# A change to a kernel

A Trainium2 kernel in raw Bass. Each change is traced through the code before it is run; then its result is given, and at the end why.

## The inputs

From the reference program:

~~~python
D_MODEL = 1024
BATCH = 1
SEQ = 128
DEPTH = 2
DEC_BATCH = 1
DEC_SEQ = 512
PAST_LEN = 128
GRID_W = 64
N_HEADS = 8
N_KV_HEADS = 2
HEAD_DIM = 64
ROPE_AXIS_DIM = HEAD_DIM // 2
ROPE_THETA = 10000.0
Q_BLOCK = 128
D_ATTN = N_HEADS * HEAD_DIM
D_KV = N_KV_HEADS * HEAD_DIM
CHUNK = 128
N_SGU_GROUPS = 4
SGU_GROUP_DIM = 64
D_SGU = N_SGU_GROUPS * SGU_GROUP_DIM
CONV_WIDTH = 3
N_CONV_GROUPS = 4
D_CONV = 256
D_MIX = D_ATTN + D_SGU + D_CONV
D_IN = D_ATTN + 2 * D_KV + 2 * D_SGU + 3 * D_CONV
N_EXPERT_GROUPS = 4
EXPERTS_PER_GROUP = 4
N_EXPERTS = N_EXPERT_GROUPS * EXPERTS_PER_GROUP
TOP_K_IN_GROUP = 2
D_EXPERT = 256
EPS = 1e-6
kernel_name = 'hybrid_diffusion_parallel_heads_step'
_drawn_inputs = setup_inputs
def setup_inputs(seed: int = 0) -> dict:
    key = jax.random.key(seed)
    ks = jax.random.split(key, 32)
    f32 = jnp.float32
    def nrm(k, shape, scale):
        return jax.random.normal(k, shape, f32) * scale
    def gain(k, shape):
        return 1.0 + 0.02 * jax.random.normal(k, shape, f32)
    D = D_MODEL
    return {
        'x_prompt': nrm(ks[0], (BATCH, SEQ, D), 1.0),
        'x_sample': nrm(ks[1], (DEC_BATCH, DEC_SEQ, D), 1.0),
        'cache_k': nrm(ks[2], (DEC_BATCH, DEPTH, PAST_LEN, N_KV_HEADS, HEAD_DIM), 1.0),
        'cache_v': nrm(ks[3], (DEC_BATCH, DEPTH, PAST_LEN, N_KV_HEADS, HEAD_DIM), 0.5),
        'c': nrm(ks[4], (DEC_BATCH, D), 1.0),
        'c_ctx': nrm(ks[5], (D,), 1.0),
        'w_ada': nrm(ks[6], (DEPTH, D, 6 * D), 0.5 * D ** -0.5),
        'b_ada': nrm(ks[7], (DEPTH, 6 * D), 0.02),
        'norm1': gain(ks[8], (DEPTH, D)),
        'w_in': nrm(ks[9], (DEPTH, D, D_IN), D ** -0.5),
        'q_norm': gain(ks[10], (DEPTH, HEAD_DIM)),
        'k_norm': gain(ks[11], (DEPTH, HEAD_DIM)),
        'sgu_w': nrm(ks[12], (DEPTH, N_SGU_GROUPS, CHUNK, CHUNK), CHUNK ** -0.5),
        'sgu_b': gain(ks[13], (DEPTH, N_SGU_GROUPS, CHUNK)),
        'conv_w': nrm(ks[14], (DEPTH, CONV_WIDTH, D_CONV), CONV_WIDTH ** -0.5),
        'out_norm': gain(ks[15], (DEPTH, D_MIX)),
        'w_out': nrm(ks[16], (DEPTH, D_MIX, D), D_MIX ** -0.5),
        'norm2': gain(ks[17], (DEPTH, D)),
        'router_g_w': nrm(ks[18], (DEPTH, D, N_EXPERT_GROUPS), D ** -0.5),
        'router_g_b': nrm(ks[19], (DEPTH, N_EXPERT_GROUPS), 0.01),
        'router_e_w': nrm(ks[20], (DEPTH, N_EXPERT_GROUPS, D, EXPERTS_PER_GROUP), D ** -0.5),
        'router_e_b': nrm(ks[21], (DEPTH, N_EXPERT_GROUPS, EXPERTS_PER_GROUP), 0.01),
        'moe_w1': nrm(ks[22], (DEPTH, N_EXPERTS, D, D_EXPERT), D ** -0.5),
        'moe_w3': nrm(ks[23], (DEPTH, N_EXPERTS, D, D_EXPERT), D ** -0.5),
        'moe_w2': nrm(ks[24], (DEPTH, N_EXPERTS, D_EXPERT, D), D_EXPERT ** -0.5),
        'final_norm': gain(ks[25], (D,)),
    }
def setup_inputs(seed=0):
    import zlib
    import numpy as np
    out = dict(_drawn_inputs(seed))
    spreads = {}
    factors = {'cache_k': 3.337,
     'cache_v': 2.776,
     'norm1': 2.748,
     'q_norm': 8.0,
     'sgu_b': 8.0,
     'out_norm': 3.333,
     'norm2': 4.001,
     'router_g_b': 7.496,
     'router_e_b': 8.0,
     'final_norm': 2.801}
    for name, (base, spread) in spreads.items():
        noise = np.random.default_rng([zlib.crc32(name.encode()), seed]).standard_normal(out[name].shape)
        drawn = base * np.exp(spread * noise) if base else spread * noise
        out[name] = __import__('jax').numpy.asarray(drawn.astype(out[name].dtype))
    for name, factor in factors.items():
        out[name] = (out[name] * factor).astype(out[name].dtype)
    return out
~~~

## The kernel

This version passes the check below. Parts that the changes do not touch are left out, as marked.

~~~python
from contextlib import ExitStack
import concourse.bass as bass
from concourse import mybir
P = 128
D = 1024
DEPTH = 2
NT = 5
NLT = 4
CTX = 4
TOK = NT * P
KD = D // P
NH, NKV, HD = 8, 2, 64
D_IN = 2048
NG, NE, EPG = 4, 16, 4
# ... lines 15 to 17 left out
N = 512
RAWS = 4
# ... lines 20 to 22 left out
MAXB = PAIRS // P + NE
LB = MAXB
# ... lines 25 to 35 left out
STREAM, START = [("ada", 0, n) for n in range(8)], [0]
for _l in range(DEPTH):
    STREAM += [("w", _l, n) for n in range(8)] + [("ada", _l, n) for n in range(8, 24)] + [("w", _l, n) for n in range(8, 12)]
    if _l + 1 < DEPTH:
        STREAM += [("ada", _l + 1, n) for n in range(8)]
# ... lines 41 to 47 stand in the diff
    "sq": 2 * NT, "ssqk": 2 * NT, "rqk": 2 * NT, "kv_raw": NT, "sv_raw": NT, "q_final": NT, "k_final": NT,
    "z_done": NT, "shifted": 64, "tap2": 1, "conv_done": 1, "sgT_psum": 1, "sgT_ready": 1, "sgu_psum": 4, "sgu_done": 4,
# ... lines 50 to 52 left out
    "attn_done": 2 * NT, "ss3": 3 * NT, "rstd3": NT, "mrg_ready": 3 * NT, "mT_psum": KD, "mT_hi": 2 * KD, "mT_lo": 2 * KD,
    "gate1_row": 32, "scale2_row": 32, "shift2_row": 32, "gate2_row": 32, "oproj_psum": 2 * NT, "oproj": 2 * NT,
# ... lines 55 to 58 left out
def f32(ap):
    return ap.bitcast(F32)
def build(nc, I, O):
    with ExitStack() as ctx:
# ... lines 63 to 65 left out
        def sem(name):
            if name not in sems:
                sems[name] = ctx.enter_context(nc.semaphore(name))
            return sems[name]
# ... lines 70 to 79 left out
        ident = sb("ident", [P, P])
        iota = sb("iota", [P, P])
        ones = sb("ones", [P, P], BF16)
# ... lines 83 to 87 left out
        piece, bpiece = misc[0:2, 0:N], misc[0:2, N:2 * N]
# ... lines 89 to 94 left out
        modc = sb("modc", [P, 16, 2])
# ... lines 96 to 106 left out
        ps = ctx.enter_context(nc.psum_tensor("ps", [P, 8, 512], F32))
        actHk = actH[:, :].rearrange("p (k t) -> p k t", k=KD)
        actLk = actL[:, :].rearrange("p (k t) -> p k t", k=KD)
# ... lines 110 to 116 left out
        xTH = actH[:, 0:1024].rearrange("p (k n) -> p k n", k=KD)
        xTL = actL[:, 0:1024].rearrange("p (k n) -> p k n", k=KD)
        hTH = actH[:, 1024:1280].rearrange("p (k n) -> p k n", k=2)
        hTL = actL[:, 1024:1280].rearrange("p (k n) -> p k n", k=2)
        mrg = pool[:, 0:5120].rearrange("p (t n) -> p t n", t=NT)
# ... lines 122 to 127 stand in the diff
        hf = pbuf[:, 0:1280].rearrange("p (b n) -> p b n", b=2)
        sv = aux[:, 0:1280].rearrange("p (t n) -> p t n", t=NT)
# ... lines 130 to 137 left out
        h2T = aux[:, 4096:5120].rearrange("p (k n) -> p k n", k=KD)
# ... lines 139 to 166 left out
        Mb = tmp(NT, NE, dt=BF16)
        pos, cnt, cmp5 = tmp(NT * NE), tmp(NE), tmp(NE, 5)
        nb_, incl, base = tmp(NE), tmp(NE), tmp(NE)
        q, eb, qd = tmp(10), tmp(10), tmp(10)
        oneb = tmp(10, LB, dt=BF16)
        tl = tmp(10, 2, LB, dt=BF16)
        eb26 = tmp(32)
        one_r = pool[:, 10240:10880].bitcast(BF16).rearrange("p (c n) -> p c n", c=10)
        s_raw = [sem(f"raw_loaded{i}") for i in range(RAWS)]
# ... lines 176 to 182 stand in the diff
        def unit_used(eng, i):
            kind, l, n = STREAM[i]
            if kind == "ada":
                eng.wait_ge(sem("ada_read"), at("ada_read", l, n + 1))
            else:
                eng.wait_ge(sem("w_lo"), at("w_lo", l, n + 1))
        def unit_loaded(eng, kind, l, n):
            i = POS[kind, l, n]
            eng.wait_ge(s_raw[i % RAWS], 16 * (i // RAWS + 1))
# ... lines 192 to 199 left out
        def _(sp):
# ... lines 201 to 204 left out
            first = 0
            def row(ap):
                return ap.partition_broadcast(P)
            def load_params(l):
                lp = sem("params_loaded")
                for qk in range(2):
                    sp.dma_start(tabs[:, :, qk, :, :], I["k_rope"]).then_inc(lp, 16)
                sp.dma_start(gains[:, 0, :], row(I["q_norm"][l])).then_inc(lp, 16)
                sp.dma_start(gains[:, 1, :], row(I["k_norm"][l])).then_inc(lp, 16)
# ... lines 214 to 217 left out
                sp.dma_start(rw[:, :, 0:NG], I["router_g_w"][l].rearrange("(k p) g -> p k g", p=P)).then_inc(lp, 16)
                for g in range(NG):
                    sp.dma_start(rw[:, :, NG + EPG * g:NG + EPG * (g + 1)],
                                 I["router_e_w"][l, g].rearrange("(k p) e -> p k e", p=P)).then_inc(lp, 16)
                sp.dma_start(rb[:, 0:NG], row(I["router_g_b"][l])).then_inc(lp, 16)
                sp.dma_start(rb[:, NG:], row(I["router_e_b"][l].rearrange("g e -> (g e)"))).then_inc(lp, 16)
                sp.dma_start(kv[:, CACHE, 0:P], I["cache_k"][0, l].rearrange("m h d -> m (h d)")).then_inc(lp, 16)
                sp.dma_start(kv[:, CACHE, P:], I["cache_v"][0, l].rearrange("m h d -> m (h d)")).then_inc(lp, 16)
            def load_taps(l):
                sp.wait_ge(sem("modc_psum"), at("modc_psum", l, 1))
                sp.wait_ge(sem("piece_done"), at("piece_done", l, 4))
                sp.dma_start(cw.rearrange("p w n -> p (w n)"), row(I["conv_w"][l].rearrange("w n -> (w n)"))
                             ).then_inc(sem("taps_loaded"), 16)
                sp.dma_start(sgw, I["sgu_w"][l].rearrange("g p q -> p g q")).then_inc(sem("taps_loaded"), 16)
            for l in range(DEPTH):
                for i in range(START[l], START[l + 1]):
# ... lines 234 to 269 left out
                    sp.dma_start(raw[:, i % RAWS, :].rearrange("p (k n) -> p k n", k=4),
                                 src.rearrange("(k p) n -> p k n", p=P)).then_inc(s_raw[i % RAWS], 16)
# ... lines 272 to 274 left out
                def load_w13(u, b, e):
# ... lines 276 to 278 left out
                    for j, w in enumerate((w1, w3)):
                        sp.dma_start(
                            raw[:, u, :].rearrange("p (k j f) -> p k j f", k=4, j=2)[:, :, j, :],
                            w[bass.ds(e, 1), u * N:(u + 1) * N, :].rearrange("a (k p) f -> p (a k) f", p=P)
                        ).then_inc(sem(f"m_raw{u}"), 16)
                def load_w2(b, e):
                    if b is not None:
                        b = b + first if isinstance(b + first, int) else sp.snap(b + first, min_val=1, max_val=DEPTH * MAXB)
# ... lines 287 to 290 left out
                def store_block(b, parity):
                    row = sp.snap(b * P, min_val=0, max_val=(MAXB - 1) * P)
                    count = sp.snap(b + first + 2, min_val=2, max_val=DEPTH * MAXB)
                    sp.wait_ge(sem("m_ya"), count)
                    sp.wait_ge(sem("m_yd"), count)
                    sp.dma_start(ys[bass.ds(row, P), :], yo[parity]).then_inc(sem(f"m_ys{parity}"), 16)
                for i in range(START[l + 1] - RAWS, START[l + 1] - 1):
                    unit_used(sp, i)
                load_w13(0, None, 0)
                load_w13(1, None, 0)
                load_w2(None, 0)
                sp.wait_ge(sem("ctl_ready"), at("ctl_ready", l, 1))
                if l == 0:
                    sp.wait_ge(sem("ys_filled"), 16 * (MAXB - MINB))
# ... lines 305 to 310 left out
                if l + 1 < DEPTH:
# ... lines 312 to 330 left out
                first = first + h * 2 + 2
            for t in range(NT):
                sp.wait_ge(sem("y_final"), t + 1)
                dst = O["y_sample"][0, t * P:(t + 1) * P, :] if t < CTX else O["y_prompt"][0]
# ... lines 335 to 337 left out
        def _(pl):
            pl.dma_start(ident[:, :], I["k_ident"]).then_inc(sem("ident_loaded"), 16)
            pl.dma_start(iota[:, :], I["k_iota"]).then_inc(sem("consts_loaded"), 16)
            pl.dma_start(pcon[:, :], I["k_pcon"]).then_inc(sem("consts_loaded"), 16)
            pl.dma_start(rt[:, 0:P], I["k_upper"]).then_inc(sem("consts_loaded"), 16)
# ... lines 343 to 348 stand in the diff
            def link(ins):
                steps[0] += 1
                ins.then_inc(sem("pool_step"), 1)
                pl.wait_ge(sem("pool_step"), steps[0])
            def rstd(src, dst, n, width, ready, count, done):
                pl.wait_ge(ready, count)
                link(pl.tensor_scalar(dst, src, 1.0 / width, EPS, ALU.mult, ALU.add))
                pl.tensor_tensor(dst, dst, nhalf[:, 0:n], ALU.pow).then_inc(done, 1)
# ... lines 357 to 370 stand in the diff
                pl.wait_ge(sem("hT_psum"), at("hT_psum", l, KD))
# ... lines 372 to 393 left out
                for g in range(4, 12):
# ... lines 395 to 397 left out
                    pl.wait_ge(sem("piece_done"), at("piece_done", l, g + 1))
                    pl.dma_start(modrow[l][:, g * N:(g + 1) * N], piece).then_inc(sem("piece_out"), 16)
                pl.dma_start(h2T.rearrange("p k n -> p (k n)"), row(I["norm2"][l])).then_inc(sem("norm2_row"), 16)
                pl.wait_ge(sem("piece_out"), at("piece_out", l, 128))
# ... lines 402 to 406 left out
                pl.wait_ge(sem("mT_psum"), at("mT_psum", l, KD))
                for c in range(2):
                    pl.dma_start(srow[:, c, :], row(modrow[l][c, 3 * D:4 * D])).then_inc(sem("shift2_row"), 16)
                if l == DEPTH - 1:
                    pl.dma_start(frow, row(I["final_norm"])).then_inc(sem("final_row"), 16)
                for i in range(2 * NT):
                    nb, t = divmod(i, NT)
                    xs = x[:, t, nb * N:(nb + 1) * N]
                    pl.wait_ge(sem("oproj"), at("oproj", l, i + 1))
                    pl.tensor_tensor(xs, xs, otmp[:, i % 4, :], ALU.add).then_inc(sem("x_attn"), 1)
                for c in range(2):
# ... lines 418 to 425 stand in the diff
                def take_idx(b, parity):
                    pl.tensor_copy(idxc[:, parity:parity + 1], idxs[:, bass.ds(b, 1)]).then_inc(sem("m_idx"), 1)
                    pl.wait_ge(sem("m_idx"), b + first + 1)
# ... lines 429 to 439 left out
                with pl.Fori(0, h) as pair:
                    for parity in range(2):
# ... lines 442 to 445 left out
                        pl.wait_ge(sem("m_tx"), (b + first) * 2 + 2)
                        pl.sem_inc(sem("pool_passed"), 1)
                        gather(parity)
                first, pairs = first + h * 2 + 2, pairs + h + 1
# ... lines 450 to 458 left out
        def _(act):
            steps = [0]
            def link(ins):
                steps[0] += 1
                ins.then_inc(sem("act_step"), 1)
                act.wait_ge(sem("act_step"), steps[0])
# ... lines 465 to 468 left out
            def norm1_scale(l, t):
                if l < DEPTH:
                    act.wait_ge(sem("rstd1"), at("rstd1", l, t + 1))
                    act.activation(xr[t], x[:, t, :], ACT.Identity, scale=stat[:, 8 + t:9 + t]).then_inc(sem("xr_ready"), 1)
# ... lines 473 to 477 left out
            first = pairs = 0
            for l in range(DEPTH):
                def split_hi(i):
# ... lines 481 to 483 left out
                    act.activation(wH[:, i % HLS, :], raw[:, POS["w", l, i] % RAWS, :], ACT.Copy).then_inc(sem("w_hi"), 1)
                split_hi(0)
                for k in range(KD):
                    act.wait_ge(sem("hT_psum"), at("hT_psum", l, k + 1))
                    if k == 0:
# ... lines 489 to 495 stand in the diff
                    act.wait_ge(sem("h_full"), at("h_full", l, 2 * k + 2))
                    act.activation(actHk[:, k, :], hf[:, k % 2, :], ACT.Copy).then_inc(sem("h_hi"), 1)
# ... lines 498 to 502 left out
                for gi in range(4 * NT):
                    nb, t = divmod(gi, NT)
                    bank = ps[:, gi % 8, :]
# ... lines 506 to 511 left out
                    if nb == 0:
                        if gi:
                            act.wait_ge(sem("ssqk"), at("ssqk", l, gi))
                        else:
                            act.wait_ge(sem("h_lo"), at("h_lo", l, KD))
                        act.activation(pbuf[:, 0:512], bank, ACT.Square).then_inc(sem("sq"), 1)
                        act.activation(mrg[:, t, 0:512], bank, ACT.Copy).then_inc(free, 1)
                    elif nb == 1:
                        j = t if t < CTX else CTXK
                        act.wait_ge(sem("ssqk"), at("ssqk", l, gi))
                        act.activation(pbuf[:, 0:P], bank[:, 0:P], ACT.Square).then_inc(sem("sq"), 1)
                        act.activation(kv[:, j, :], bank[:, 0:256], ACT.Copy).then_inc(sem("kv_raw"), 1)
                        act.activation(mrg[:, t, 512:768], bank[:, 256:512], ACT.Copy).then_inc(free, 1)
                    elif nb == 2:
                        act.activation(sv[:, t, :], bank[:, 0:256], ACT.Copy).then_inc(sem("sv_raw"), 1)
                        act.activation(mrg[:, t, 768:1024], bank[:, 256:512], ACT.Copy).then_inc(free, 1)
                    else:
                        act.activation(z[:, t, :], bank[:, 0:256], ACT.Copy).then_inc(free, 1)
# ... lines 530 to 603 left out
                o_low(2 * NT - 1)
                branch_squares(CTX)
# ... lines 606 to 612 stand in the diff
                for t in range(NT):
                    act.wait_ge(sem("x_attn"), at("x_attn", l, NT + t + 1))
# ... lines 615 to 625 left out
                def m_split(i, b):
                    act.wait_ge(sem(f"m_raw{i}"), (b + 1) * (32 if i < 2 else 16))
                    act.activation(wH[:, i, :], raw[:, i, :], ACT.Copy).then_inc(sem(f"m_hi{i}"), 1)
                w_read(act, l, 11)
                for i in range(2):
                    m_split(i, first)
                    act.wait_ge(sem("rt_exp_in"), at("rt_exp_in", l, i + 1))
                    e_ = (ex, d_)[i]
                    act.activation(e_, e_, ACT.Exp).then_inc(sem("rt_exp"), 1)
                act.activation(nmax[:, 2:4], nmax[:, 0:2], ACT.Silu)
                def x_hi(h, b):
                    act.wait_ge(sem("m_tx"), b * 2 + h + 1)
                    act.activation(actH[:, N * h:N * h + N], ps[:, 1 + h, :], ACT.Copy).then_inc(sem("m_xh"), 1)
                def block_body(b, parity, pair, left):
                    if left >= 1:
                        x_hi(0, b + 1)
                    m_split(2, b)
# ... lines 643 to 646 left out
                    if left >= 1:
                        m_split(1, b + 1)
# ... lines 649 to 654 left out
                    act.activation(yo[parity][:, 0:N], ps[:, 4, :], ACT.Copy).then_inc(sem("m_ya"), 1)
# ... lines 656 to 662 left out
                act.wait_ge(sem("m_w13"), first * 2 + 1)
# ... lines 664 to 669 left out
                first, pairs = first + h * 2 + 2, pairs + h + 1
                for t in range(NT + 2):
                    if t < NT:
                        act.wait_ge(sem(f"y_in{t}"), 32 * (l + 1))
                        act.activation(y1[t], y1[t], ACT.Identity, scale=gate[:, 0, t:t + 1]).then_inc(sem("y_scaled"), 1)
# ... lines 675 to 679 left out
            act.wait_ge(sem("out_done"), 16 * 2 * DEPTH)
        @block.vector
        def _(dve):
            steps = [0]
            def link(ins):
                steps[0] += 1
                ins.then_inc(sem("dve_step"), 1)
                dve.wait_ge(sem("dve_step"), steps[0])
# ... lines 688 to 692 left out
            dve.tensor_copy(upper[:, :], rt[:, 0:P]).then_inc(sem("upper_ready"), 1)
            dve.memset(ones[:, :], 1.0).then_inc(sem("upper_ready"), 1)
# ... lines 695 to 711 stand in the diff
                                         in1=bc(cols[:, KD * (1 + l):KD * (2 + l)], 2), op0=ALU.add, op1=ALU.mult
                                         ).then_inc(sem("a1_ready"), 1)
            def final_norm(t):
                dve.wait_ge(sem("rstd1"), at("rstd1", DEPTH, t + 1))
                dve.scalar_tensor_tensor(out=x[:, t, :], in0=x[:, t, :], scalar=stat[:, 8 + t:9 + t], in1=frow,
                                         op0=ALU.mult, op1=ALU.mult).then_inc(sem("y_final"), 1)
            for g in range(4):
                piece_add(0, g)
            modc_out(0)
            first = pairs = 0
            for l in range(DEPTH):
# ... lines 723 to 745 left out
                for gi in range(4 * NT):
# ... lines 747 to 751 left out
                    if nb < 2:
# ... lines 753 to 773 left out
                        dve.tensor_tensor(src, t1, t2, ALU.add).then_inc(sem(final), 1)
# ... lines 775 to 800 left out
                def o_high(g):
# ... lines 802 to 806 left out
                    dve.tensor_tensor(dst, ps[:, 6, :].rearrange("p (h s d) -> p h s d", h=4, s=2)[:, :, 0, :], dst,
                                      ALU.add).then_inc(sem("o_read"), 1)
# ... lines 809 to 820 left out
                for u in range(NT * NH + 1):
                    if u < NT * NH:
# ... lines 823 to 827 left out
                        dve.tensor_reduce(nmax[:, u % 2:u % 2 + 1], flat[:, 2 * N * (u % 2):2 * N * (u % 2) + keys], X, ALU.max, negate=True).then_inc(sem("nmax"), 1)
# ... lines 829 to 840 left out
                    if u < NLT * NH:
# ... lines 842 to 844 left out
                        if h == 4 or h == 7:
                            piece_add(l, 4 + 2 * t + h // 7)
                o_high(2 * NT - 1)
                normalise(CTX)
# ... lines 849 to 855 stand in the diff
                                             ).then_inc(sem("mT_lo"), 1)
# ... lines 857 to 859 left out
                for c in range(2):
                    dve.scalar_tensor_tensor(out=arow[:, c, :], in0=arow[:, c, :], scalar=1.0, in1=h2T.rearrange("p k n -> p (k n)"),
                                             op0=ALU.add, op1=ALU.mult).then_inc(sem("a2_row"), 1)
                dve.wait_ge(sem("gate1_row"), at("gate1_row", l, 32))
                dve.wait_ge(sem("mT_psum"), at("mT_psum", l, KD))
                for i in range(2 * NT):
# ... lines 866 to 869 left out
                    dve.tensor_tensor(otmp[:, i % 4, :], ps[:, i % 8, :], grow[:, int(t == CTX), nb * N:(nb + 1) * N],
                                      ALU.mult).then_inc(sem("oproj"), 1)
                dve.wait_ge(sem("a2_row"), at("a2_row", l, 2))
                dve.wait_ge(sem("shift2_row"), at("shift2_row", l, 32))
                for t in range(NT):
                    c = int(t == CTX)
# ... lines 876 to 880 left out
                    hb = h2b[:, t % 2, :]
# ... lines 882 to 889 stand in the diff
                tidx, toff = pcon[:, 40:41], pcon[:, 41:46]
                link(dve.tensor_tensor(lg, ps[:, 4, 0:100].rearrange("p (t n) -> p t n", t=NT), mid(rb[:, :], NT), ALU.add))
# ... lines 892 to 903 left out
                link(dve.scalar_tensor_tensor(out=e2, in0=o1, scalar=-1e30, in1=es, op0=ALU.mult, op1=ALU.add))
                first_max(e2, em2, o2)
                dve.wait_ge(sem("rt_exp"), at("rt_exp", l, 1))
# ... lines 907 to 924 stand in the diff
                link(dve.tensor_tensor(base, incl, nb_, ALU.subtract))
# ... lines 926 to 933 left out
                link(dve.tensor_tensor(eb, eb, qd, ALU.add))
                link(dve.scalar_tensor_tensor(out=q, in0=qd, scalar=-128.0, in1=q, op0=ALU.mult, op1=ALU.add))
# ... lines 936 to 940 left out
                for c in range(2):
                    link(dve.tensor_tensor(tl[:, c * NT:(c + 1) * NT, 1, :], oneb[:, c * NT:(c + 1) * NT, :], bc(toff, LB), ALU.mult))
                dve.sem_inc(sem("lists"), 1)
                for i in range(3):
                    n = min(10, LB - 10 * i)
# ... lines 946 to 948 left out
                link(dve.tensor_scalar(eb26[:, 1:1 + LB], eb26[:, 1:1 + LB], float(NE - 1), None, ALU.min))
                evens = bidx.rearrange("p (b two) -> p b two", two=2)[:, 2:, 0]
                link(dve.tensor_tensor(pr2[:, 0:LB // 2 - 2], incl[:, 15:16].to_broadcast([P, LB // 2 - 2]), evens, ALU.is_gt))
                link(dve.reduce_sum(eb26[:, 0:1], pr2[:, 0:LB // 2 - 2], X))
# ... lines 953 to 959 stand in the diff
                link(dve.tensor_tensor(idf[:, 0, :], idf[:, 0, :], empt, ALU.add))
                link(dve.tensor_scalar(idf[:, 0, :], idf[:, 0, :], 0.0, None, ALU.max))
# ... lines 962 to 968 stand in the diff
                link(dve.tensor_tensor(gate[:, 0, :], em1, pg, ALU.mult))
                link(dve.tensor_tensor(gate[:, 1, :], gate[:, 0, :], d_, ALU.mult))
                def x_lo(h, b):
                    dve.wait_ge(sem("m_xh"), b * 2 + h + 1)
                    dve.tensor_tensor(actL[:, N * h:N * h + N], ps[:, 1 + h, :], f32(actH[:, N * h:N * h + N]),
                                      ALU.subtract).then_inc(sem("m_xl"), 1)
                def block_body(b, parity, pair, left):
# ... lines 976 to 990 left out
                    dve.tensor_copy(yo[parity][:, N:], ps[:, 5, :]).then_inc(sem("m_yd"), 1)
# ... lines 992 to 1003 left out
                first, pairs = first + h * 2 + 2, pairs + h + 1
                dve.sem_inc(sem("moe_split_done"), 1)
                dve.wait_ge(sem("gate2_row"), at("gate2_row", l, 32))
                for t in range(NT):
# ... lines 1008 to 1012 left out
                    dve.tensor_tensor(x[:, t, :], x[:, t, :], y1[t], ALU.add).then_inc(sem("x_moe"), 1)
                    if l == DEPTH - 1 and t == 0:
                        dve.wait_ge(sem("final_row"), 16)
                    if l == DEPTH - 1 and t:
                        final_norm(t - 1)
            dve.wait_ge(sem("x_moe"), at("x_moe", DEPTH - 1, NT))
            final_norm(NT - 1)
        @block.tensor
        def _(pe):
            pe.wait_ge(sem("c_silu"), 1)
            pe.wait_ge(sem("ident_loaded"), 16)
            def three(out, aH, aL, slot_, cols_, first, last):
                pe.matmul(out, aH, wH[:, slot_, cols_], start=first, stop=False)
                pe.matmul(out, aH, wL[:, slot_, cols_], start=False, stop=False)
# ... lines 1027 to 1034 stand in the diff
                m = pe.matmul(ps[0:2, ada_bank(g), :], csil[:, kt, :], w[:, kt % 4, :], start=(kt == 0), stop=(kt == KD - 1))
                if kt % 4 == 3:
                    m.then_inc(sem("ada_read"), 1)
# ... lines 1038 to 1050 stand in the diff
                def h_chunk(k):
# ... lines 1052 to 1058 stand in the diff
                h_chunk(1)
                for i in range(8):
                    nb, half = divmod(i, 2)
                    for k in range(4):
                        kt = 4 * half + k
                        if nb == 0:
                            pe.wait_ge(sem("h_lo"), at("h_lo", l, kt + 1))
# ... lines 1066 to 1109 left out
                for u in range(NT * NH + 2):
# ... lines 1111 to 1146 left out
                    if u < NLT * NH:
                        t, h = divmod(u, NH)
                        if h < 2:
                            if h == 0 and t:
                                pe.wait_ge(sem("piece_done"), at("piece_done", l, 4 + 2 * t))
                            q_round(t + 1, h)
                        else:
# ... lines 1154 to 1156 left out
                            for j in range(steps[h - 2], steps[h - 1]):
                                ada_mm(l, 32 + 16 * t + j)
                pe.wait_ge(sem("o_read"), at("o_read", l, 2 * NT))
                def merged_chunk(k):
                    for t in range(NT):
                        if k == 0:
                            pe.wait_ge(sem("mrg_ready"), at("mrg_ready", l, 3 * t + 3))
                        if t == 0 and k >= 2:
# ... lines 1165 to 1171 stand in the diff
                merged_chunk(1)
                for i in range(8, 12):
                    nb, half = divmod(i - 8, 2)
                    for k in range(4):
                        kt = 4 * half + k
                        if nb == 0:
                            pe.wait_ge(sem("mT_lo"), at("mT_lo", l, 2 * kt + 2))
                        if k == 0:
                            pe.wait_ge(sem("w_lo"), at("w_lo", l, i + 1))
                        for t in range(NT):
                            gi = nb * NT + t
                            if kt == 0 and gi >= 8:
                                pe.wait_ge(sem("oproj"), at("oproj", l, gi - 7))
                            m = three(ps[:, gi % 8, :], actHk[:, kt, t * P:(t + 1) * P], actLk[:, kt, t * P:(t + 1) * P],
                                      i % HLS, slice(k * N, (k + 1) * N), kt == 0, kt == KD - 1)
                            if kt == KD - 1:
                                m.then_inc(sem("oproj_psum"), 1)
                        if k == 3 and half == 0:
# ... lines 1190 to 1195 stand in the diff
                    if t >= 2:
                        pe.wait_ge(sem("h2T"), at("h2T", l, t - 1))
# ... lines 1198 to 1224 stand in the diff
                    for k in range(4):
                        m = pe.transpose(ps[:, 1 + h, k * P:(k + 1) * P], xg[:, parity, h * N + k * P:h * N + (k + 1) * P], ident[:, :])
                    m.then_inc(sem("m_tx"), 1)
                def w13(h, b):
                    pe.wait_ge(sem("m_xl"), b * 2 + h + 1)
                    pe.wait_ge(sem(f"m_lo{h}"), b + 1)
                    for k in range(4):
                        kt = 4 * h + k
                        m = three(ps[:, 0, :], xTH[:, kt, :], xTL[:, kt, :], h, slice(k * N, (k + 1) * N), kt == 0, kt == KD - 1)
# ... lines 1234 to 1265 left out
                first, pairs = first + h * 2 + 2, pairs + h + 1
# ... lines 1267 to 1295 left out
def kernel(**inputs):
# ... lines 1297 to 1300 left out
    arrays, I, O = {}, {}, {}
    for name, a in {**inputs, **shape_constants()}.items():
        a = np.ascontiguousarray(a)
        arrays[f"in_{name}"] = a
        I[name] = nc.dram_tensor(f"in_{name}", a.shape, mybir.dt.from_np(a.dtype), kind="ExternalInput").ap()
    for name, shape in _OUTS:
        O[name] = nc.dram_tensor(f"out_{name}", shape, F32, kind="ExternalOutput").ap()
# ... lines 1308 to 1310 left out
~~~

## The check

Each version is built for the chip and then run in the instruction-level simulator with its race detector on. The run must end, and the outputs must be finite and agree with the reference within bounds. A version can fail by a data race, a semaphore race, a deadlock, NaN or inf, wrong values, a read of memory that it has not written, or a refusal by the build. The simulator fills memory that was never written with NaN and refuses most reads of bytes that still belong to an earlier tile.

## Change 1, to the kernel above

~~~diff
--- before.py
+++ after.py
@@ -41,7 +41,7 @@
     START.append(len(STREAM))
 POS = {u: i for i, u in enumerate(STREAM)}
 PER_LAYER = {
-    "ada_read": 24, "piece_done": 12, "piece_out": 8 * 16, "bias_in": 12 * 16,
+    "ada_read": 24, "piece_done": 12, "piece_out": 8 * 16,
     "norm2_row": 16, "a2_row": 2, "params_loaded": 15 * 16, "taps_loaded": 32, "tabs": 6, "modc_part": 3, "modc_psum": 1, "a1_ready": 1,
     "ss1": NT, "rstd1": NT, "xr_ready": NT, "hT_psum": KD, "h_full": 2 * KD, "h_hi": KD, "h_lo": KD,
     "w_hi": 12, "w_lo": 12, "w_used": 6, "proj": 4 * NT, "proj_read": 4 * NT, "zpn_zero": 2,
@@ -122,6 +122,7 @@
         aux = pool[:, 5120:10240]
         pbuf = pool[:, 10240:11776]
         kv = pool[:, 11776:13312].rearrange("p (j n) -> p j n", j=NKEY)
+        bias0 = pool[0:2, 5120:5120 + 4 * N]
         y1 = [pool[:, c:c + D] for c in (2048, 0, 4096, 7168, 9216)]
         y2 = [pool[:, c:c + D] for c in (3072, 1024, 10240, 8192, 11776)]
         xr = y1
@@ -176,7 +177,7 @@
         flat = ps[:, :, :].rearrange("p b n -> p (b n)")
         W_AT = {32: 8, 35: 9, 38: 10}
         def ada_bank(g):
-            return 6 + g % 2 if g < 4 else 7
+            return 6 if g < 4 else 7
         block = ctx.enter_context(nc.Block())
         def at(name, l, n):
             return l * PER_LAYER[name] + n
@@ -343,6 +344,7 @@
             for l in range(DEPTH):
                 pl.dma_start(cols[:, KD * (1 + l):KD * (2 + l)], I["norm1"][l].rearrange("(k p) -> p k", p=P),
                              allow_slow_non_contiguous=True).then_inc(sem("norm1_loaded"), 16)
+            pl.dma_start(bias0, I["b_ada"][0, 0:4 * N].partition_broadcast(2)).then_inc(sem("bias0_in"), 16)
             pl.memset(nhalf[:, :], -0.5).then_inc(sem("nhalf_set"), 1)
             pl.wait_ge(sem("nhalf_set"), 1)
             steps = [0]
@@ -357,14 +359,12 @@
             def row(ap):
                 return ap.partition_broadcast(P)
             def bias_in(l, g):
-                if g or l:
+                if l or g > 4:
                     pl.wait_ge(sem("piece_done"), at("piece_done", l, g))
                 pl.dma_start(bpiece, I["b_ada"][l, g * N:(g + 1) * N].partition_broadcast(2)).then_inc(sem("bias_in"), 16)
             def rstd1(l):
                 for t in range(NT):
                     rstd(stat[:, t:t + 1], stat[:, 8 + t:9 + t], 1, D, sem("ss1"), at("ss1", l, t + 1), sem("rstd1"))
-            for g in range(4):
-                bias_in(0, g)
             rstd1(0)
             first = pairs = 0
             for l in range(DEPTH):
@@ -418,8 +418,11 @@
                     pl.dma_start(grow[:, c, :], row(modrow[l][c, 5 * D:6 * D])).then_inc(sem("gate2_row"), 16)
                 for t in range(NT):
                     rstd(stat[:, t:t + 1], stat[:, 8 + t:9 + t], 1, D, sem("ss2"), at("ss2", l, t + 1), sem("rstd2"))
-                    if l + 1 < DEPTH and t:
-                        bias_in(l + 1, t - 1)
+                    if l + 1 < DEPTH and t in (0, 2):
+                        bias_in(l + 1, t // 2)
+                if l + 1 < DEPTH:
+                    bias_in(l + 1, 2)
+                    bias_in(l + 1, 3)
                 pl.wait_ge(sem("list_psum"), at("list_psum", l, 1))
                 pl.memset(xg[:, 1, :], 0.0).then_inc(sem("xg_zero"), 1)
                 pl.wait_ge(sem("xg_zero"), at("xg_zero", l, 1))
@@ -489,7 +492,7 @@
                         act.wait_ge(sem("a1_ready"), at("a1_ready", l, 1))
                     if k >= 2:
                         act.wait_ge(sem("h_lo"), at("h_lo", l, k - 1))
-                    act.activation(hf[:, k % 2, 0:512], ps[:, 7 - 2 * (k % 2), :], ACT.Identity,
+                    act.activation(hf[:, k % 2, 0:512], ps[:, 5 + 2 * (k % 2), :], ACT.Identity,
                                    bias=modc[:, k, 0:1], scale=modc[:, KD + k, 0:1]).then_inc(sem("h_full"), 1)
                     act.activation(hf[:, k % 2, 512:640], ps[:, 6, 0:P], ACT.Identity,
                                    bias=modc[:, k, 1:2], scale=modc[:, KD + k, 1:2]).then_inc(sem("h_full"), 1)
@@ -606,7 +609,7 @@
                 for k in range(KD):
                     act.wait_ge(sem("mT_psum"), at("mT_psum", l, k + 1))
                     on = cols[:, k:k + 1]
-                    act.activation(actHk[:, k, 0:512], ps[:, 7 - 2 * (k % 2), :], ACT.Identity, scale=on).then_inc(sem("mT_hi"), 1)
+                    act.activation(actHk[:, k, 0:512], ps[:, 5 + 2 * (k % 2), :], ACT.Identity, scale=on).then_inc(sem("mT_hi"), 1)
                     act.activation(actHk[:, k, 512:640], ps[:, 6, 0:P], ACT.Identity, scale=on).then_inc(sem("mT_hi"), 1)
                 split_hi(11)
                 act.wait_ge(sem("out_done"), 32 * (l + 1))
@@ -695,17 +698,21 @@
             dve.wait_ge(sem("upper_ready"), 2)
             def piece_add(l, g):
                 dve.wait_ge(sem("ada_read"), at("ada_read", l, 2 * g + 2))
-                dve.wait_ge(sem("bias_in"), at("bias_in", l, 16 * (g + 1)))
+                if l == 0 and g < 4:
+                    dve.wait_ge(sem("bias0_in"), 16)
+                else:
+                    dve.wait_ge(sem("bias_in"), 16 * (12 * l + g - 3))
                 if 0 < g < 4:
                     dve.wait_ge(sem("modc_part"), at("modc_part", l, g))
                 elif g == 4:
                     dve.wait_ge(sem("modc_psum"), at("modc_psum", l, 1))
                 elif g > 4 or l:
                     dve.wait_ge(sem("piece_out"), at("piece_out", l, 16 * (g - 4)) if g else at("piece_out", l, 0))
-                dve.tensor_tensor(piece, ps[0:2, ada_bank(g), :], bpiece, ALU.add).then_inc(sem("piece_done"), 1)
+                bias = bias0[:, g * N:(g + 1) * N] if l == 0 and g < 4 else bpiece
+                dve.tensor_tensor(piece, ps[0:2, ada_bank(g), :], bias, ALU.add).then_inc(sem("piece_done"), 1)
             def modc_out(l):
                 dve.wait_ge(sem("modc_psum"), at("modc_psum", l, 1))
-                link(dve.tensor_copy(modc[:, :, :].rearrange("p k c -> p (k c)"), ps[:, 5, 256:288]))
+                link(dve.tensor_copy(modc[:, :, :].rearrange("p k c -> p (k c)"), ps[:, 7, 0:32]))
                 if l == 0:
                     dve.wait_ge(sem("norm1_loaded"), 16 * DEPTH)
                 dve.scalar_tensor_tensor(out=modc[:, KD:, :], in0=modc[:, KD:, :], scalar=1.0,
@@ -849,7 +856,7 @@
                 for k in range(KD):
                     dve.wait_ge(sem("mT_hi"), at("mT_hi", l, 2 * k + 2))
                     on = cols[:, k:k + 1]
-                    dve.scalar_tensor_tensor(out=actLk[:, k, 0:512], in0=ps[:, 7 - 2 * (k % 2), :], scalar=on, in1=f32(actHk[:, k, 0:512]),
+                    dve.scalar_tensor_tensor(out=actLk[:, k, 0:512], in0=ps[:, 5 + 2 * (k % 2), :], scalar=on, in1=f32(actHk[:, k, 0:512]),
                                              op0=ALU.mult, op1=ALU.subtract).then_inc(sem("mT_lo"), 1)
                     dve.scalar_tensor_tensor(out=actLk[:, k, 512:640], in0=ps[:, 6, 0:P], scalar=on,
                                              in1=f32(actHk[:, k, 512:640]), op0=ALU.mult, op1=ALU.subtract
@@ -882,8 +889,8 @@
                     link(dve.scalar_tensor_tensor(out=hb, in0=x[:, t, :], scalar=stat[:, 8 + t:9 + t], in1=arow[:, c, :],
                                                   op0=ALU.mult, op1=ALU.mult))
                     dve.tensor_tensor(hb, hb, srow[:, c, :], ALU.add).then_inc(sem("h2"), 1)
-                    if l + 1 < DEPTH and t:
-                        piece_add(l + 1, t - 1)
+                    if l + 1 < DEPTH and t in (0, NT - 1):
+                        piece_add(l + 1, t // (NT - 1))
                 dve.wait_ge(sem("ss2"), at("ss2", l, NT))
                 dve.wait_ge(sem("logits"), at("logits", l, NT))
                 pri, thr, bidx = pcon[:, 0:4], pcon[:, 4:9], pcon[:, 9:9 + LB]
@@ -907,18 +914,18 @@
                 link(dve.reduce_sum(pg, ex, X))
                 link(dve.reciprocal(pg, pg))
                 dve.tensor_tensor(d_, em2, em1, ALU.subtract).then_inc(sem("rt_exp_in"), 1)
-                if l + 1 < DEPTH:
-                    modc_out(l + 1)
                 for c, o in enumerate((o1, o2)):
                     link(dve.tensor_tensor(M[:, c].rearrange("p t (g e) -> p t g e", g=4), bc(og, 4),
                                            o.unsqueeze(2).to_broadcast([P, NT, 4, 4]), ALU.mult))
                 dve.tensor_tensor(Mb, M[:, 0], M[:, 1], ALU.add).then_inc(sem("choice"), 1)
+                if l + 1 < DEPTH:
+                    piece_add(l + 1, 2)
                 def m_split(i, b):
                     dve.wait_ge(sem(f"m_hi{i}"), b + 1)
                     dve.tensor_tensor(wL[:, i, :], raw[:, i, :], f32(wH[:, i, :]), ALU.subtract).then_inc(sem(f"m_lo{i}"), 1)
                 dve.wait_ge(sem("counts_psum"), at("counts_psum", l, 1))
                 link(dve.tensor_copy(pos, ps[:, 5, 0:NT * 16]))
-                link(dve.tensor_copy(cnt, ps[:, 6, 0:16]))
+                link(dve.tensor_copy(cnt, ps[:, 4, 0:16]))
                 link(dve.tensor_tensor(cmp5, bc(cnt, 5), mid(thr, 16), ALU.is_gt))
                 link(dve.reduce_sum(nb_, cmp5, X))
                 link(dve.tensor_tensor_scan(incl, pcon[:, 46:62], nb_, 0.0, ALU.mult, ALU.add))
@@ -953,7 +960,7 @@
                 link(dve.tensor_copy(ctl[0:1, 0:1 + LB], eb26[0:1, 0:1 + LB]))
                 dve.wait_ge(sem("list_psum"), at("list_psum", l, 1))
                 idf, empt = pr2[:, 0:2 * LB].rearrange("p (s b) -> p s b", s=2), pr2[:, 2 * LB:3 * LB]
-                link(dve.tensor_copy(idf.rearrange("p s b -> p (s b)"), ps[:, 7, 0:2 * LB]))
+                link(dve.tensor_copy(idf.rearrange("p s b -> p (s b)"), ps[:, 0, 0:2 * LB]))
                 link(dve.tensor_scalar(empt, idf[:, 0, :], 0.0, float(NOROW), ALU.is_equal, ALU.mult))
                 link(dve.scalar_tensor_tensor(out=idf[:, 0, :], in0=idf[:, 0, :], scalar=-1.0, in1=idf[:, 1, :],
                                               op0=ALU.add, op1=ALU.add))
@@ -962,7 +969,11 @@
                 link(dve.tensor_copy(idxs[:, :], idf[:, 0, :]))
                 dve.sem_inc(sem("ctl_ready"), 1)
                 m_split(0, first)
+                if l + 1 < DEPTH:
+                    piece_add(l + 1, 3)
                 m_split(1, first)
+                if l + 1 < DEPTH:
+                    modc_out(l + 1)
                 dve.wait_ge(sem("rt_exp"), at("rt_exp", l, 2))
                 link(dve.tensor_scalar(em1, d_, 1.0, None, ALU.add))
                 link(dve.reciprocal(em1, em1))
@@ -1027,8 +1038,8 @@
                 return pe.matmul(out, aL, wH[:, slot_, cols_], start=False, stop=last)
             def ada_mm(l, j):
                 g, kt = divmod(j, KD)
-                if kt == 0 and (g >= 2 or l):
-                    pe.wait_ge(sem("piece_done"), at("piece_done", l, g if g >= 4 else max(g - 1, 0)))
+                if kt == 0 and (g or l):
+                    pe.wait_ge(sem("piece_done"), at("piece_done", l, g))
                 if kt % 4 == 0:
                     unit_loaded(pe, "ada", l, j // 4)
                 w = raw[:, POS["ada", l, j // 4] % RAWS, :].rearrange("p (k n) -> p k n", k=4)
@@ -1038,13 +1049,14 @@
             def modc_cols(l, g):
                 pe.wait_ge(sem("piece_done"), at("piece_done", l, g + 1))
                 for j in range(4):
-                    m = pe.transpose(ps[:, 5, 256 + 8 * g + 2 * j:258 + 8 * g + 2 * j], piece[:, j * P:(j + 1) * P], ident[0:2, 0:2])
+                    m = pe.transpose(ps[:, 7, 8 * g + 2 * j:8 * g + 2 * j + 2], piece[:, j * P:(j + 1) * P], ident[0:2, 0:2])
                 m.then_inc(sem("modc_psum" if g == 3 else "modc_part"), 1)
-            for g in range(5):
-                for j in range(8 * g, min(8 * g + 8, 32)):
-                    ada_mm(0, j)
-                if g:
-                    modc_cols(0, g - 1)
+            def ada_piece(l, g):
+                for j in range(KD * g, KD * (g + 1)):
+                    ada_mm(l, j)
+            for g in range(4):
+                ada_piece(0, g)
+                modc_cols(0, g)
             first = pairs = 0
             for l in range(DEPTH):
                 pe.wait_ge(sem("xr_ready"), at("xr_ready", l, NT))
@@ -1052,7 +1064,7 @@
                     if k >= 1:
                         pe.wait_ge(sem("h_full"), at("h_full", l, 2 * k))
                     for t in range(NT):
-                        bank = 6 if t == CTX else 7 - 2 * (k % 2)
+                        bank = 6 if t == CTX else 5 + 2 * (k % 2)
                         m = pe.transpose(ps[:, bank, P * (t % 4):P * (t % 4) + P], xr[t][:, k * P:(k + 1) * P], ident[:, :])
                     m.then_inc(sem("hT_psum"), 1)
                 h_chunk(0)
@@ -1165,7 +1177,7 @@
                             pe.wait_ge(sem("mT_lo"), at("mT_lo", l, 2 * k - 2))
                         if t == CTX and k >= 1:
                             pe.wait_ge(sem("mT_lo"), at("mT_lo", l, 2 * k))
-                        bank = 6 if t == CTX else 7 - 2 * (k % 2)
+                        bank = 6 if t == CTX else 5 + 2 * (k % 2)
                         m = pe.transpose(ps[:, bank, P * (t % 4):P * (t % 4) + P], mrg[:, t, k * P:(k + 1) * P], ident[:, :])
                     m.then_inc(sem("mT_psum"), 1)
                 merged_chunk(0)
@@ -1190,6 +1202,9 @@
                             m.then_inc(sem("w_used"), 1)
                         if nb == 0 and kt + 2 < KD:
                             merged_chunk(kt + 2)
+                if l + 1 < DEPTH:
+                    pe.wait_ge(sem("oproj"), at("oproj", l, 7))
+                    ada_piece(l + 1, 0)
                 pe.wait_ge(sem("oproj"), at("oproj", l, 2 * NT))
                 for t in range(NT):
                     pe.wait_ge(sem("h2"), at("h2", l, t + 1))
@@ -1198,27 +1213,34 @@
                     for k in range(KD):
                         m = pe.transpose(ps[:, 2 * (t % 2) + k // 4, (k % 4) * P:(k % 4) * P + P], h2b[:, t % 2, k * P:(k + 1) * P], ident[:, :])
                     m.then_inc(sem("h2T_psum"), 1)
+                    if l + 1 < DEPTH and t:
+                        if t == 1:
+                            modc_cols(l + 1, 0)
+                        ada_mm(l + 1, 6 + 2 * t)
+                        ada_mm(l + 1, 7 + 2 * t)
                     pe.wait_ge(sem("h2T"), at("h2T", l, t + 1))
                     for k in range(KD):
                         m = pe.matmul(ps[:, 4, 20 * t:20 * t + 20], h2T[:, k, :], rw[:, k, :], start=(k == 0), stop=(k == KD - 1))
                     m.then_inc(sem("logits"), 1)
-                    if l + 1 < DEPTH:
-                        if t:
-                            modc_cols(l + 1, t - 1)
-                        for j in range(8 * t, min(8 * t + 8, 32)):
-                            ada_mm(l + 1, j)
+                if l + 1 < DEPTH:
+                    modc_cols(l + 1, 1)
+                    ada_piece(l + 1, 2)
                 pe.wait_ge(sem("choice"), at("choice", l, 1))
                 pe.matmul(ps[:, 5, 0:NT * 16], upper[:, :], Mb, start=True, stop=False, skip_group_check=True)
                 for t in range(NT - 1):
                     pe.matmul(ps[:, 5, (t + 1) * 16:NT * 16], ones[:, :], Mb[:, t, :].unsqueeze(1).to_broadcast([P, NT - 1 - t, 16]),
                               start=False, stop=(t == NT - 2), skip_group_check=True)
                 for t in range(NT):
-                    m = pe.matmul(ps[:, 6, 0:16], ones[:, :], Mb[:, t, :], start=(t == 0), stop=(t == NT - 1))
+                    m = pe.matmul(ps[:, 4, 0:16], ones[:, :], Mb[:, t, :], start=(t == 0), stop=(t == NT - 1))
                 m.then_inc(sem("counts_psum"), 1)
                 pe.wait_ge(sem("lists"), at("lists", l, 1))
                 for c in range(10):
-                    m = pe.matmul(ps[:, 7, 0:2 * LB], one_r[:, c, :], tl[:, c, :, :].rearrange("p s b -> p (s b)"), start=(c == 0), stop=(c == 9))
+                    m = pe.matmul(ps[:, 0, 0:2 * LB], one_r[:, c, :], tl[:, c, :, :].rearrange("p s b -> p (s b)"), start=(c == 0), stop=(c == 9))
                 m.then_inc(sem("list_psum"), 1)
+                if l + 1 < DEPTH:
+                    modc_cols(l + 1, 2)
+                    ada_piece(l + 1, 3)
+                    modc_cols(l + 1, 3)
                 def x_chunks(h, b, parity, pair):
                     if h == 0:
                         pe.wait_ge(sem(f"m_g{parity}"), (pair + 1) * 16)
~~~

### Trace

1. The diff in order.
   - `PER_LAYER` drops `bias_in`.
   - `bias0` is new, at pool partitions 0:2, columns 5120:7168.
   - `ada_bank` gives bank 6 for g<4 and bank 7 otherwise.
   - Pool adds one `bias0` DMA on `bias0_in`, drops four early `bias_in` calls, and spreads `bias_in(l+1, 0..3)` over and after the rstd2 loop.
   - ACT, DVE and PE chunk banks go from `7 - 2*(k%2)` to `5 + 2*(k%2)`.
   - `piece_add` has new bias waits. The modulation columns move from bank 5 columns 256:288 to bank 7 columns 0:32.
   - DVE moves `piece_add(l+1, g)` to t=0, t=4, after `choice`, and after `m_split(0)`. `modc_out(l+1)` moves after `m_split(1)`.
   - Counts move to bank 4 and lists to bank 0.
   - PE moves pieces of l+1: piece 0 before the h2 loop, piece 1 inside it, piece 2 before `choice`, piece 3 after `list_psum`.

2. `bias0`: does it overlap early data? `xr = y1` starts at 2048, 0, 4096, 7168 and 9216, each 1024 wide. None meets 5120:7168. `sv` covers 5120:6400, but ACT writes it in the projection, after `a1_ready` and so after all four adds. The DMA source holds 2048 floats, matching `4 * N`. The first reader waits `bias0_in` >= 16, and one DMA gives exactly 16. Closed by that wait.

3. `bias_in` counts. Layer 0 issues g=4..11, reaching 128. `piece_add(0,4)` waits 16*(4-3)=16 and `piece_add(0,11)` waits 128. Layer 1 g=0 waits 16*9=144, g=3 waits 192, g=11 waits 320, and 20 DMAs give 320. `bias_in(1,1)` waits `piece_done` 13, so bpiece has been read before it is overwritten. The removed wait at (0,4) guarded a first use of bpiece, which no earlier piece reads now. These counts agree.

4. Bank 7 for the modulation columns. Can `h_chunk(1)` overwrite bank 7 before `modc_out` reads it? `h_chunk(1)` waits `h_full` 2. ACT's k=0 `h_full` comes after `a1_ready`, which DVE increments after the `modc_out` copy. `h_chunk(0)` writes banks 5 and 6, and `modc_cols(0,3)` waited for `piece_done` 4, the last bank 6 read. The order holds.

5. Bank 6 for `ada_piece(1,0)`. The output projection tile gi=6 uses bank 6. The added `oproj` wait of 7 means that tile was read. Pieces 1, 2 and 3 wait `piece_done` at(1,g) = 13, 14, 15, so each waits for its predecessor's evacuation. Counts in bank 4 follow `choice`, which DVE signals after reading the logits there. Lists in bank 0 follow the last `h2T`, whose wait precedes the last logits. No collision appears.

6. Raw slots. With DEPTH=2, layer 0 contributes 8 ada, 8 w, 16 ada, 4 w and 8 ada of layer 1, so `START[1]` = 44. Units 36..43 are ("ada",1,0..7). A piece is eight `ada_mm` calls with `ada_read` raised at `kt % 4 == 3`, so piece 3 is units 6 and 7, stream entries 42 and 43.

7. Who waits on those units? SP runs `for i in range(START[l + 1] - RAWS, START[l + 1] - 1): unit_used(sp, i)`, that is i = 40, 41, 42, and only then `load_w13(0, None, 0)`. For ada entries, `unit_used` waits `ada_read` >= at(1, n+1): 24+5=29, 30 and 31. The value 31 comes from piece 3's first half. So the first expert weights cannot be loaded before PE has run `ada_mm(1, 27)`.

8. When does PE reach that? Its order is now the h2 loop, `modc_cols(1,1)`, `ada_piece(1,2)` (`ada_read` reaches 24+6=30), the wait on `choice`, the counts, the wait on `lists`, the list matmuls, `modc_cols(1,2)`, then `ada_piece(1,3)`. So 31 needs both `choice` and `lists` from DVE.

9. Does DVE need the expert weights before `choice`? Before `reduce_sum(pg, ex, X)` and before Mb, DVE runs `dve.wait_ge(sem("rt_exp"), at("rt_exp", l, 1))`, a wait for 1 in layer 0. The increment comes from ACT:
   `for i in range(2): m_split(i, first); act.wait_ge(rt_exp_in ...); act.activation(e_, e_, ACT.Exp).then_inc(sem("rt_exp"), 1)`.
   The first `m_split(0, 0)` stands before the first Exp and begins with `act.wait_ge(sem("m_raw0"), 32)`. With `first` = 0 the threshold is (0+1)*32 = 32, and the two DMAs of `load_w13(0, ...)` give 16 each.

10. The circle in layer 0: DVE waits `rt_exp` 1; ACT waits `m_raw0` 32 before that Exp; SP waits `ada_read` 31 before those DMAs; PE waits `choice` before the matmuls that raise `ada_read` past 30; DVE raises `choice` only after `rt_exp`. Could something else fill a link? `ada_read` is incremented only in `ada_mm`, and all calls in PE order before `choice` total 24+2+2+2=30. The Trainium skill's architecture page states that each engine has its own instruction stream and that engines synchronize only through semaphores; and no later instruction in one of these queues can jump its own wait. Before the change, pieces 0..3 all ran in the t loop ahead of `choice`, which reached 32. The body of `load_w13` is partly left out, but its call follows the three waits in printed code.

11. Remaining moves, briefly. Within the t loop, piece 0 completes before `h2` is awaited, and `piece_add(1,0)` at DVE t=0 finds `ada_read` 26 and `bias_in` 144 from Pool t=0. `piece_add(1,1)` at t=4 needs `modc_part` from `modc_cols(1,0)` at PE t=1, and `ada_read` 28 from `ada_mm(1,14)` and `ada_mm(1,15)` at t=4. Those PE calls at t=4 follow the h2T transposes, which need `h2` 5; DVE raises it before `piece_add(1,1)`. That link closes, so execution does reach the circle. Pool waits for `piece_done` 15, which is past the block.

12. Weighing. The bias and bank changes close on their waits. The circle of steps 7 to 10 depends on no timing and is met in layer 0's routing. The forecast is a deadlock with DVE at `rt_exp`, ACT at `m_raw0`, SP at `ada_read` and PE at `choice`.

Verdict before the run: it deadlocks (chance of passing: 3 in 100).

### Result

The version deadlocked.

~~~text
DeadlockException: Deadlock detected!
simulate(): machine quiescent with 52 timeline(s) still parked — deadlock:
  core 0 I-1273: parked on SemWait { wait: SyncWait { sync_type: semaphore, id: 114, ant_name: Some("piece_done"), wait_mode: sem_ge_imm, wait_value: Some(15), wait_reg: None }, receive_overhead_ns: 8 }
  core 0 I-185: parked on SemWait { wait: SyncWait { sync_type: semaphore, id: 106, ant_name: Some("ada_read"), wait_mode: sem_ge_imm, wait_value: Some(31), wait_reg: None }, receive_overhead_ns: 0 }
  core 0 I-2344: parked on SemWait { wait: SyncWait { sync_type: semaphore, id: 122, ant_name: Some("m_raw0"), wait_mode: sem_ge_imm, wait_value: Some(32), wait_reg: None }, receive_overhead_ns: 8 }
  core 0 I-4022: parked on SemWait { wait: SyncWait { sync_type: semaphore, id: 215, ant_name: Some("rt_exp"), wait_mode: sem_ge_imm, wait_value: Some(1), wait_reg: None }, receive_overhead_ns: 7 }
[cut]
~~~

## Trying a fix

Step 10 names this circle. The cut message shows DVE at `rt_exp` 1, ACT at `m_raw0` 32 and SP at `ada_read` 31; `piece_done` 15 is Pool's `bias_in(1, 3)`, behind it. ACT's early `m_split` is the link to move; piece 3 can then stay late.

~~~diff
--- before.py
+++ after.py
@@ -632,9 +632,10 @@
                 w_read(act, l, 11)
                 for i in range(2):
-                    m_split(i, first)
                     act.wait_ge(sem("rt_exp_in"), at("rt_exp_in", l, i + 1))
                     e_ = (ex, d_)[i]
                     act.activation(e_, e_, ACT.Exp).then_inc(sem("rt_exp"), 1)
                 act.activation(nmax[:, 2:4], nmax[:, 0:2], ACT.Silu)
+                for i in range(2):
+                    m_split(i, first)
                 def x_hi(h, b):
                     act.wait_ge(sem("m_tx"), b * 2 + h + 1)
~~~

Both Exps now need only `rt_exp_in`, which DVE raises before `choice`. PE then passes `choice` and `lists` and raises `ada_read` to 31, SP loads the expert weights, and ACT splits them. DVE's `m_split(0, first)` follows `lists` and `piece_add(1, 2)`, so piece 3 never waits on it. Every count is unchanged. The remaining risk is a second fault that the deadlock hid, such as an overlap of `piece` or a late bank 6 or 7 use in left-out lines. Chance of passing: 80 in 100.

The patched version passed the check.

The run confirms that moving both `m_split` calls behind the Exps cures the circle; the patched version was not run on a chip. "so piece 3 never waits on it" holds for its matmuls only: `piece_add(l + 1, 3)` follows DVE's `m_split(0, first)`. Given up is the overlap of ACT's first splits with the wait for `rt_exp_in`. SP's `unit_used` loop is another place: slots 0 and 1 need only 29 and 30.

## Why change 1 failed

A wait can end only if the increments that it counts do not stand behind it in a circle of queues. That follows from the code's queue order. The Trainium skill's hang page names an unsatisfiable set of semaphore waits as a cause of hangs, so a chip would hang too. Before the change, PE had released all the slots before it first waited for DVE's routing choice.

The trace in hindsight. The forecast was right, and by the real cause. Steps 7 to 10 decided it, and they hold.

The bias counts 128, 144, 192 and 320 of step 3 hold when recounted, as do the bank orders of steps 4 and 5.

Step 2 rests partly on left-out buffer views. Step 10 says so itself for `load_w13`. PE's place in step 12 is not in the printed message.

The result bears out step 11's claim that execution reaches the circle. The patched version shows no further fault in the bias and bank changes under this check.

To carry over. When work that frees a shared buffer slot is moved behind a later wait on its queue, find every queue that waits for that slot's release count. Then follow what those queues hold back, until the chain ends or returns to the new wait.
